# A change to a kernel

A Trainium2 kernel in Tile for eight cores. Each change is traced through the code before it is run; then its result is given, and at the end why.

## The inputs

From the reference program:

~~~python
D_MODEL = 1024
BATCH = 1
SEQ = 512
DEPTH = 2
N_META = 16
N_A_LAYERS = DEPTH // 2
N_B_LAYERS = DEPTH - N_A_LAYERS
POOL_WINDOWS = (2, 4, 8, 16)
POOL_GROUP = D_MODEL // len(POOL_WINDOWS)
SB_HEADS = 16
SB_HEAD_DIM = D_MODEL // SB_HEADS
Q_BLOCK = 128
PEER_HEADS = 8
PEER_N_KEYS = 128
PEER_N_EXPERTS = PEER_N_KEYS * PEER_N_KEYS
PEER_TOPK = 16
PEER_QUERY_DIM = 256
PEER_HALF = PEER_QUERY_DIM // 2
PEER_CHUNK = 16
EPS = 1e-6
kernel_name = "yoco_pool_stickbreak_peer"
_drawn_inputs = setup_float32
def setup_float32(seed: int = 0) -> dict:
    key = jax.random.key(0)
    ks = jax.random.split(key, 16)
    f = jnp.float32
    D = D_MODEL
    nrm = lambda k, shape, s: jax.random.normal(k, shape, f) * s
    return {
        "x": jax.random.normal(ks[0], (BATCH, SEQ, D), f),
        "meta_tokens": nrm(ks[1], (N_META, D), 1.0),
        "norm_mix": 1.0 + nrm(ks[2], (DEPTH, D), 0.02),
        "norm_ffn": 1.0 + nrm(ks[3], (DEPTH, D), 0.02),
        "pool_w": nrm(ks[4], (N_A_LAYERS, len(POOL_WINDOWS), POOL_GROUP, POOL_GROUP), POOL_GROUP ** -0.5),
        "pool_scale": 0.5 + nrm(ks[5], (N_A_LAYERS, D), 0.05),
        "kv_norm": 1.0 + nrm(ks[6], (D,), 0.02),
        "w_kv": nrm(ks[7], (D, 2 * D), D ** -0.5),
        "k_norm": 1.0 + nrm(ks[8], (SB_HEAD_DIM,), 0.02),
        "w_q": nrm(ks[9], (N_B_LAYERS, D, D), D ** -0.5),
        "q_norm": 1.0 + nrm(ks[10], (N_B_LAYERS, SB_HEAD_DIM), 0.02),
        "w_o": nrm(ks[11], (N_B_LAYERS, D, D), D ** -0.5),
        "peer_wq": nrm(ks[12], (DEPTH, D, PEER_HEADS * PEER_QUERY_DIM), D ** -0.5),
        "peer_keys": nrm(ks[13], (DEPTH, PEER_HEADS, 2, PEER_N_KEYS, PEER_HALF), PEER_HALF ** -0.5),
        "peer_u": nrm(ks[14], (DEPTH, PEER_N_EXPERTS, D), D ** -0.5),
        "peer_v": nrm(ks[15], (DEPTH, PEER_N_EXPERTS, D), 0.25),
    }
def setup_float32(seed=0):
    import zlib
    import numpy as np
    out = dict(_drawn_inputs(seed))
    spreads = {}
    factors = {'norm_mix': 2.785, 'kv_norm': 3.449, 'k_norm': 6.424, 'q_norm': 6.15}
    for name, (base, spread) in spreads.items():
        noise = np.random.default_rng([zlib.crc32(name.encode()), seed]).standard_normal(out[name].shape)
        drawn = base * np.exp(spread * noise) if base else spread * noise
        out[name] = __import__('jax').numpy.asarray(drawn.astype(out[name].dtype))
    for name, factor in factors.items():
        out[name] = (out[name] * factor).astype(out[name].dtype)
    return out
def setup_inputs():
    return {k: jnp.asarray(v).astype(jnp.bfloat16) for k, v in setup_float32(0).items()}
~~~

## The kernel

This version passes the check below. Parts that the changes do not touch are left out, as marked.

~~~python
import numpy as np
import ml_dtypes
import concourse.bass as bass
from concourse import mybir
BF = mybir.dt.bfloat16
F32 = mybir.dt.float32
U32 = mybir.dt.uint32
AF = mybir.ActivationFunctionType
OP = mybir.AluOpType
AX = mybir.AxisListType
GROUPS = [list(range(8))]
NEG = -30000.0
EPS = 1e-6
WINDOWS = (2, 4, 8, 16)
ROWN = [16, 8, 5, 4, 3, 2, 2, 2]
NCAND = 50
TIE = 1e-4
def input_shard_spec():
    core = ("core_a", "core_b", "hbm")
    return {
        "peer_u": (None, core, None),
        "peer_v": (None, core, None),
        "w_q": (None, None, core),
    }
def _band_tables():
    band = np.zeros((8, 96, 4, 66), np.float32)
    rc = np.zeros((8, 66, 4), np.float32)
    for r in range(8):
# ... lines 29 to 35 left out
        for c in range(66):
            pos = 16 + 64 * r + c if c < 64 else 2 * r + (c - 64)
            for g, w in enumerate(WINDOWS):
                cnt = min(pos + 1, w)
                for p in range(pos - cnt + 1, pos + 1):
                    band[r, rows[p], g, c] += 1.0
# ... lines 42 to 44 left out
def kernel(tc, ins, outs):
    from contextlib import ExitStack
    with ExitStack() as es:
        _body(tc, ins, outs, es)
def _body(tc, ins, outs, es):
# ... lines 50 to 59 left out
    dr = es.enter_context(tc.tile_pool(name="dr", bufs=2, space=bass.MemoryType.DRAM))
# ... lines 61 to 90 left out
    xin = wk.tile([96, 1024], BF, name="xin", tag="S1")
# ... lines 92 to 95 left out
    xown = wk.tile([66, 1024], BF, name="xown", tag="act")
    nc.sync.dma_start(out=xown[0:64, :], in_=x[0, bass.ds(pid * 64, 64), :])
    nc.sync.dma_start(out=xown[64:66, :], in_=meta[bass.ds(pid * 2, 2), :])
    cbt = consts.tile([128, 640], BF, name="cbt")
# ... lines 100 to 105 left out
    qs = consts.tile([128, 25], F32, name="qs")
    nc.gpsimd.dma_start(out=qs[:], in_=qs_d[:, :])
    qm = consts.tile([16, 49], F32, name="qm")
    nc.gpsimd.dma_start(out=qm[:], in_=qm_d[:, :])
    qsb = consts.tile([128, 17], BF, name="qsb")
    qmb = consts.tile([16, 17], BF, name="qmb")
    nc.gpsimd.tensor_copy(out=qsb[:], in_=qs[:, 0:17])
    nc.gpsimd.tensor_copy(out=qmb[:], in_=qm[:, 0:17])
    band = consts.tile([96, 4, 66], BF, name="band")
    nc.sync.dma_start(out=band[:], in_=band_d[bass.ds(pid, 1), :, :].rearrange("o p (g t) -> (o p) g t", g=4))
    rc = consts.tile([66, 4], F32, name="rc")
    nc.sync.dma_start(out=rc[:], in_=rc_d[bass.ds(pid, 1), :].rearrange("o (t g) -> (o t) g", g=4))
    mhalf = consts.tile([128, 1], F32, name="mhalf")
    nc.vector.memset(mhalf[:], -0.5)
    def bcast(ap1024, rows, name, tag):
        t = consts.tile([rows, 1024], BF, name=name, tag=tag)
        nc.gpsimd.dma_start(out=t[:], in_=ap1024.broadcast_to([rows, 1024]))
        return t
    g_mix0 = bcast(ins["norm_mix"][0:1, :], 96, "g_mix0", "gA")
    pw = wk.tile([128, 4, 2, 256], BF, name="pw", tag="split")
    nc.gpsimd.dma_start(out=pw[:], in_=ins["pool_w"][0].rearrange("g (k p) d -> p g k d", p=128))
    psc = wk.tile([66, 1024], BF, name="psc", tag="S2")
    nc.gpsimd.dma_start(out=psc[:], in_=ins["pool_scale"][0:1, :].broadcast_to([66, 1024]))
    g_ffn0 = bcast(ins["norm_ffn"][0:1, :], 66, "g_ffn0", "gC")
    def load_wq(layer, after=None, lazy=False):
        t = big.tile([128, 8, 2048], BF, name="wq", tag="wq")
        if after is not None:
            nc.gpsimd.tensor_copy(out=t[:, 0, 0:2048:512], in_=after[:, 0:4, 0, 0])
        src = ins["peer_wq"][layer].rearrange("(q d) n -> q d n", d=8)
        kt = wk.tile([128, 16, 128], BF, name="knat", tag="qT")
        nc.sync.dma_start(out=kt[:], in_=ins["peer_keys"][layer].rearrange("h p (m r) c -> (h p m) r c", r=16))
        def part(k):
            nc.sync.dma_start(out=t[:, :, 512 * k:512 * k + 512], in_=src[:, :, 512 * k:512 * k + 512])
        if lazy:
            return t, kt, part
        for k in range(4):
            part(k)
        return t, kt
    def load_v(layer, after=None):
        t = big.tile([128, 16, 1024], BF, name="vw")
        if after is not None:
            nc.gpsimd.tensor_copy(out=t[0:1, 0:16:4, 0:1], in_=after)
        src = ins["peer_v"][layer].rearrange("(i p) d -> p i d", p=128)
        for k in range(0, 16, 4):
            nc.sync.dma_start(out=t[:, k:k + 4, :], in_=src[:, k:k + 4, :])
        return t
    def load_u(layer, lazy=False):
        ut = big.tile([128, 4, 2048, 2], BF, name="ut", tag="ut")
        ut32 = ut[:].rearrange("q b e p -> q b (e p)").bitcast(F32)
        src = ins["peer_u"][layer].rearrange("(e r) (a f) -> a r e f", r=32, a=4)
        blocks = {}
        def part(k):
            t = blocks[k] = un.tile([128, 8, 256], BF, name="unat", tag="unat")
            for a in range(4):
                nc.sync.dma_start(out=t[32 * a:32 * a + 32, :, :], in_=src[a, :, 8 * k:8 * k + 8, :])
        def flip(k):
            t32 = blocks[k][:].rearrange("q e f -> q (e f)").bitcast(F32).rearrange("q (e c b) -> q e b c", e=8, b=4)
            o32 = ut32[:, :, 256 * k:256 * k + 256].rearrange("q b (e r) -> q e b r", e=8)
            for b in range(4):
                nc.vector.transpose(out=o32[:, :, b, :], in_=t32[:, :, b, :])
        if lazy:
            return ut, part, flip
        for k in range(8):
            part(k)
            flip(k)
        return ut
    def transpose_k(kt):
        t = wk.tile([128, 16, 128], BF, name="keysT", tag="keysT")
        tv = t[:].rearrange("c h n -> c (h n)").rearrange("c (q r) -> c r q", r=16)
        for b in range(2):
            p = ps.tile([128, 8, 128], BF, name="ps")
            for k in range(8):
                nc.tensor.transpose(p[:, k, :], kt[:, b * 8 + k, :], identb)
            nc.any.tensor_copy(out=tv[:, b * 8:(b + 1) * 8, :], in_=p[:])
        return t
    def rstd_of(src, rows, junk):
        ss = st.tile([rows, 1], F32, name="ss")
        nc.scalar.activation(junk[:], src, AF.Square, accum_out=ss[:])
        nc.vector.tensor_scalar(ss[:], ss[:], 1.0 / 1024, EPS, OP.mult, OP.add)
        r = st.tile([rows, 1], F32, name="rs")
        nc.gpsimd.tensor_tensor(out=r[:], in0=ss[:], in1=mhalf[0:rows, :], op=OP.pow)
        return r
    def rstd_sum(T, n=2):
        ss = st.tile([T, 1], F32, name="ss")
        nc.vector.reduce_sum(out=ss[:], in_=ssq[0:T, 0:n], axis=AX.X)
        nc.vector.tensor_scalar(ss[:], ss[:], 1.0 / 1024, EPS, OP.mult, OP.add)
        r = st.tile([T, 1], F32, name="rs")
        nc.gpsimd.tensor_tensor(out=r[:], in0=ss[:], in1=mhalf[0:T, :], op=OP.pow)
        return r
    def to_T(hn, T):
        p = ps.tile([128, 8, 128], BF, name="ps")
        for d in range(8):
            nc.tensor.transpose(p[:, d, 0:T], hn[:, d * 128:(d + 1) * 128], identb[0:T, 0:T])
        t = wk.tile([128, 8, T], BF, name="hnT", tag="hnT")
        nc.vector.tensor_copy(out=t[:], in_=p[:, :, 0:T])
        return t
    def allgather(dst, src, pattern="R p k t -> S p R k t"):
        with tc.collective(replica_groups=GROUPS, shared_outs=[dst], sems=1) as cc:
            (recv,) = cc.sems
            inc = cc.remote_dma_broadcast_einops(dst, src, remote_sem=recv, repeat=pattern)
            cc.wait_inc(recv, inc, acquire=[dst])
    def alltoall(dst, src, pattern="R p S f -> S p R f"):
        with tc.collective(replica_groups=GROUPS, shared_outs=[dst], sems=1) as cc:
            (recv,) = cc.sems
            inc = cc.remote_dma_broadcast_einops(dst, src, remote_sem=recv, rearrange=pattern)
            cc.wait_inc(recv, inc, acquire=[dst])
    u0, upart, flip = load_u(0, lazy=True)
    wq0, kn0, wpart = load_wq(0, lazy=True)
    for k in range(4):
        wpart(k)
    for k in range(8):
        upart(k)
    hn0 = wk.tile([96, 1024], BF, name="hn0", tag="hn")
    r0 = rstd_of(xin[:], 96, hn0)
    hf0 = wk.tile([96, 1024], F32, name="hf0", tag="qf")
    scratch = big.tile([96, 2, 1024], BF, name="vw")
    hl0 = scratch[:, 0]
    pooled = wk.tile([128, 2, 8, 66], BF, name="pooled", tag="hnT2")
    h = wk.tile([66, 1024], F32, name="h")
    ssq = wk.tile([66, 4], F32, name="ssq")
    hnj = wk.tile([66, 1024], BF, name="hnj", tag="rr")
    with tc.manual_schedule(engines={mybir.EngineType.PE, mybir.EngineType.DVE, mybir.EngineType.Activation}):
        pb, pm = {}, {}
        for s in range(7):
            if s < 4:
                g = s
                sl = slice(g * 256, g * 256 + 256)
                nc.vector.scalar_tensor_tensor(out=hf0[:, sl], in0=xin[:, sl], scalar=r0[:], in1=g_mix0[:, sl],
                                               op0=OP.mult, op1=OP.mult)
                nc.scalar.copy(hn0[:, sl], hf0[:, sl])
            if 1 <= s < 5:
                g = s - 1
                sl = slice(g * 256, g * 256 + 256)
                nc.vector.tensor_tensor(out=hl0[:, sl], in0=hf0[:, sl], in1=hn0[:, sl], op=OP.subtract)
                pb[g] = ps.tile([128, 2, 66], F32, name="ps")
                for k in range(2):
                    c0 = g * 256 + k * 128
                    nc.tensor.matmul(pb[g][:, k, :], lhsT=hn0[:, c0:c0 + 128], rhs=band[:, g, :], start=True, stop=False)
                    nc.tensor.matmul(pb[g][:, k, :], lhsT=hl0[:, c0:c0 + 128], rhs=band[:, g, :], start=False, stop=True)
                nc.scalar.copy(pooled[:, 0, 2 * g:2 * g + 2, :], pb[g][:])
            if 2 <= s < 6:
                g = s - 2
                nc.vector.tensor_tensor(out=pooled[:, 1, 2 * g:2 * g + 2, :], in0=pb[g][:],
                                        in1=pooled[:, 0, 2 * g:2 * g + 2, :], op=OP.subtract)
                pm[g] = ps.tile([66, 256], F32, name="ps")
                for k in range(4):
                    nc.tensor.matmul(pm[g][:], lhsT=pooled[:, k // 2, 2 * g + k % 2, :], rhs=pw[:, g, k % 2, :],
                                     start=(k == 0), stop=(k == 3))
            if s >= 3:
                g = s - 3
                sl = slice(g * 256, g * 256 + 256)
                tmp = st.tile([66, 256], F32, name="mixs")
                nc.vector.scalar_tensor_tensor(out=tmp[:], in0=pm[g][:], scalar=rc[:, g:g + 1], in1=psc[:, sl],
                                               op0=OP.mult, op1=OP.mult)
                eng = nc.gpsimd if g < 3 else nc.vector
                eng.tensor_tensor(out=h[:, sl], in0=tmp[:], in1=xown[:, sl], op=OP.add)
                nc.scalar.activation(hnj[:, sl], h[:, sl], AF.Square, accum_out=ssq[:, g:g + 1])
    early = transpose_k(kn0)
    todo = list(range(8))
    def turn(layer, n=1):
        for _ in range(n):
            if layer == 0 and todo:
                flip(todo.pop(0))
    def fold_load():
        gl = consts.tile([18, 128], BF, name="gl")
        nc.sync.dma_start(out=gl[0:8, :], in_=ins["norm_mix"][1].rearrange("(k p) -> k p", p=128))
        nc.sync.dma_start(out=gl[8:16, :], in_=ins["kv_norm"].rearrange("(k p) -> k p", p=128))
        for a in range(2):
            nc.sync.dma_start(out=gl[16:17, a * 64:a * 64 + 64], in_=ins["q_norm"][0:1, :])
            nc.sync.dma_start(out=gl[17:18, a * 64:a * 64 + 64], in_=ins["k_norm"][:].unsqueeze(0))
        wqk = wk.tile([128, 2, 8, 128], BF, name="wqk", tag="keysT")
        wva = wk.tile([128, 8, 128], BF, name="wva", tag="hnT2")
        wqa = [wqk[:, 0], wqk[:, 1], wva[:]]
        wkv = ins["w_kv"].rearrange("(k p) c -> p k c", p=128)
        nc.sync.dma_start(out=wqa[0], in_=ins["w_q"][0].rearrange("(k p) c -> p k c", p=128))
        nc.sync.dma_start(out=wqa[1], in_=wkv[:, :, bass.ds(pid * 128, 128)])
        nc.sync.dma_start(out=wqa[2], in_=wkv[:, :, bass.ds(pid * 128 + 1024, 128)])
        return gl, wqa
    def fold(gl, wqa):
        pg = ps.tile([128, 18], BF, name="ps")
        nc.tensor.transpose(pg[:], gl[:], identb[0:18, 0:18])
        gT = consts.tile([128, 18], F32, name="gT")
        nc.vector.tensor_copy(out=gT[:], in_=pg[:])
        gqk = consts.tile([128, 1], F32, name="gqk")
        nc.vector.tensor_tensor(out=gqk[:], in0=gT[:, 16:17], in1=gT[:, 17:18], op=OP.mult)
        for m in range(3):
            gb = gT[:, (0 if m == 0 else 8):(8 if m == 0 else 16)].unsqueeze(2).to_broadcast([128, 8, 128])
            nc.vector.tensor_tensor(out=wqa[m], in0=wqa[m], in1=gb, op=OP.mult)
        return wqa, gqk
    later = {}
    def peer(layer, h, T, wq, knat, utiles, vw, gffn, done):
        NT = 8 * T
        fine = layer == 0
        hn = wk.tile([T, 1024], BF, name="hn", tag="hn")
        r = rstd_sum(T, 4 if fine else 2)
        every = wk.tile([128, 8, 8, T], BF, name="every", tag="every")
        hnT = hnT2 = None
        if fine:
            hf = wk.tile([T, 1024], F32, name="hf", tag="qf")
            hl = scratch[0:T, 1]
            hnT2 = wk.tile([128, 2, 8, T], BF, name="hnT2", tag="hnT2")
            half = lambda x, y: x.rearrange("t (q d) -> t q d", d=8)[:, :, 4 * y:4 * y + 4]
            with tc.manual_schedule(engines={mybir.EngineType.PE, mybir.EngineType.DVE, mybir.EngineType.Activation}):
                p = [ps.tile([128, 8, 128], BF, name="ps") for _ in range(2)]
                def turned(s_, y):
                    src = (hn[:], hl)[s_]
                    for d in range(4 * y, 4 * y + 4):
                        nc.tensor.transpose(p[s_][:, d, 0:T], src[:, d:1024:8], identb[0:T, 0:T])
                for y in range(2):
                    nc.vector.scalar_tensor_tensor(out=half(hf[:], y), in0=half(h[0:T, :], y), scalar=r[:],
                                                   in1=half(gffn[0:T, :], y), op0=OP.mult, op1=OP.mult)
                    nc.scalar.copy(half(hn[:], y), half(hf[:], y))
                    turned(0, y)
                for y in range(2):
                    nc.vector.tensor_tensor(out=half(hl, y), in0=half(hf[:], y), in1=half(hn[:], y), op=OP.subtract)
                    turned(1, y)
                nc.scalar.copy(hnT2[:, 0], p[0][:, :, 0:T])
                nc.vector.tensor_copy(out=hnT2[:, 1], in_=p[1][:, :, 0:T])
            allgather(every[:], hnT2[:, 0])
        else:
            hnT = wk.tile([128, 8, T], BF, name="hnT", tag="hnT")
            nc.vector.scalar_tensor_tensor(out=hn[:], in0=h[0:T, :], scalar=r[:], in1=gffn[0:T, :], op0=OP.mult, op1=OP.mult)
            p = ps.tile([128, 8, 128], BF, name="ps")
# ... lines 329 to 331 left out
            allgather(every[:], hnT[:])
        keysT = early if fine else transpose_k(knat)
        with tc.manual_schedule(engines={mybir.EngineType.PE, mybir.EngineType.DVE, mybir.EngineType.Activation,
                                        mybir.EngineType.SP}):
            experts(layer, h, T, wq, keysT, utiles, vw, hnT, hnT2, every, done)
    def experts(layer, h, T, wq, keysT, utiles, vw, hnT, hnT2, every, done):
        fine = layer == 0
        ut = utiles
        act = wk.tile([128, 16, 8, T], BF, name="act", tag="act")
        wide = T == 64
        umm = {}
        made = []
        def unit():
            z = len(made)
            made.append(z)
            if wide:
                i, hf = z - z % 2, z % 2
                if hf == 0:
                    umm[0] = mm.tile([128, 2, 512], F32, name="mm")
                p = umm[0]
                for k in range(8):
                    nc.tensor.matmul(p[:, hf, :], lhsT=ut[:, k // 2, z * 128:(z + 1) * 128, k % 2],
                                     rhs=every[:, :, k, :], start=(k == 0), stop=(k == 7))
                if hf == 1:
                    nc.scalar.activation(act[:, i:i + 2, :, :].rearrange("j i r t -> j i (r t)"), p[:], AF.Gelu)
                return
            p = mm.tile([128, 2, 512], F32, name="mm")
            for hf in range(2):
                for k in range(8):
                    nc.tensor.matmul(p[:, hf, 0:264], lhsT=ut[:, k // 2, z * 128:(z + 1) * 128, k % 2],
                                     rhs=every[:, hf * 4:hf * 4 + 4, k, :], start=(k == 0), stop=(k == 7))
            nc.scalar.activation(act[:, z, :, :].rearrange("j (f r) t -> j f (r t)", f=2), p[:, :, 0:264], AF.Gelu)
        qT = wk.tile([128, 2, 2, 8, T], BF, name="qT", tag="qT")
        nt = 2 if fine else 1
        NQ = (T + 3) // 4
        sets = [(128, 4)] + ([(16, 1)] if fine else [])
        S = [wk.tile([128, 2, 4, 128], F32, name="S%d" % p_, tag="S%d" % p_) for p_ in (1, 2)]
        S = [[x[:, 0] for x in S], [x[:, 1] for x in S]]
        efs = [wk.tile([128, 4, 128], F32, name="e1f", tag="keysT"), wk.tile([128, 4, 128], F32, name="e2f", tag="qf")]
        es = [wk.tile([128, 2, 4, 128], BF, name="e1", tag="qT"), wk.tile([128, 2, 4, 128], BF, name="e2", tag="hn")]
        V = [[S[0]], [S[1]]]
        EF, EB = [efs], [es]
        if fine:
            mt = wk.tile([16, 1024], F32, name="mt", tag="split")
# ... lines 376 to 381 left out
            qz = wk.tile([128, 2, 2, 136], BF, name="qz")
            nc.gpsimd.memset(qz[:], 0.0)
        def query(p_, hb):
            p = ps.tile([128, 2, T], F32, name="ps")
            for hh in range(2):
                blk = (hb * 2 + hh) * 2 + p_
                for k in range(8 * nt):
                    nc.tensor.matmul(p[:, hh, :], lhsT=wq[:, k // nt, blk * 128:(blk + 1) * 128],
                                     rhs=hnT2[:, k % nt, k // nt, :] if fine else hnT[:, k, :],
                                     start=(k == 0), stop=(k == 8 * nt - 1))
            hs = slice(hb * 2, hb * 2 + 2)
            nc.scalar.copy(qT[:, 0, p_, hs, :], p[:])
            if fine:
                nc.vector.tensor_tensor(out=qT[:, 1, p_, hs, :], in0=p[:], in1=qT[:, 0, p_, hs, :], op=OP.subtract)
        def scores(p_):
            p = ps.tile([128, 4, 128], F32, name="ps")
            for hh in range(4):
                for hg in range(2):
                    hd = hg * 4 + hh
                    for s_ in range(nt):
                        nc.tensor.matmul(p[64 * hg:64 * hg + 64, hh, :], lhsT=qT[:, s_, p_, hd, 0:64],
                                         rhs=keysT[:, hd * 2 + p_, :], start=(s_ == 0), stop=(s_ == nt - 1))
            nc.scalar.copy(S[0][p_], p[:])
            if fine:
                for s_ in range(2):
                    nc.gpsimd.tensor_copy(out=qz[:, s_, p_, :].rearrange("c (h x) -> c h x", x=17)[:, :, 0:9:8],
                                          in_=qT[:, s_, p_, :, 64:66])
                pm = ps.tile([16, 128], F32, name="ps")
                for hd in range(8):
                    for s_ in range(2):
                        nc.tensor.matmul(pm[:], lhsT=qz[:, s_, p_, hd * 16:hd * 16 + 16], rhs=keysT[:, hd * 2 + p_, :],
                                         start=(hd + s_ == 0), stop=(hd + s_ == 8))
                nc.scalar.copy(V[0][1][p_], pm[:].unsqueeze(1))
        for hb in range(4):
            query(1, hb)
            if hb == 3:
                scores(1)
            query(0, hb)
        scores(0)
        turn(layer, 2)
        if fine:
            unit()
            unit()
        def small(shape, name, dt=F32):
            return [wk.tile([R, H] + shape, dt, name="%s%d" % (name, R)) for R, H in sets]
        v1, v2 = small([16], "v1"), small([16], "v2")
        x1, x2 = small([8], "x1", U32), small([8], "x2", U32)
        nm = [wk.tile([R, 2, H], F32, name="nm%d" % R) for R, H in sets]
        vs, xs = (v1, v2), (x1, x2)
        NS = range(len(sets))
        for p_ in (1, 0):
            for g in NS:
                for hd in range(sets[g][1]):
                    nc.vector.max(out=vs[p_][g][:, hd, 0:8], in_=V[0][g][p_][:, hd, :])
                nc.vector.tensor_scalar(nm[g][:, 1 - p_], vs[p_][g][:, :, 0], -1.0, None, OP.mult)
                for hd in range(sets[g][1]):
                    nc.scalar.activation(EF[g][p_][:, hd, :], V[0][g][p_][:, hd, :], AF.Exp, bias=nm[g][:, 1 - p_, hd:hd + 1])
        turn(layer)
        rr = wk.tile([128, NQ, 128], BF, name="rr", tag="rr")
        ed = dr.tile([2, T, 16, 128], BF, name="ed")
        if T % 4:
            nc.gpsimd.memset(rr[:, NQ - 1, :], 0.0)
        def ship(p_):
            ty = 1 - p_
            for g in NS:
                nc.scalar.copy(EB[g][p_][:, 0], EF[g][p_])
                nc.gpsimd.tensor_tensor(out=EB[g][p_][:, 1], in0=EF[g][p_], in1=EB[g][p_][:, 0], op=OP.subtract)
            for hg in range(2):
                nc.sync.dma_start(out=ed[ty, 0:64].rearrange("t (s h) j -> t s h j", s=2)[:, :, 4 * hg:4 * hg + 4, :],
                                  in_=es[p_][64 * hg:64 * hg + 64])
            if fine:
                for t in range(2):
                    nc.sync.dma_start(out=ed[ty, 64 + t].rearrange("(s h) j -> h s j", s=2), in_=mb[8 * t:8 * t + 8, p_])
        def fetch(p_):
            ty = 1 - p_
            for u in range(4):
                n = (T - u + 3) // 4
                sv = ed[ty, u:u + 4 * (n - 1) + 1:4, :, :]
                nc.sync.dma_start(out=rr[ty * 64 + u * 16:ty * 64 + u * 16 + 16, 0:n, :], in_=sv.rearrange("q r j -> r q j"))
        for g in NS:
            for hd in range(sets[g][1]):
                nc.vector.scalar_tensor_tensor(out=EF[g][0][:, hd, :], in0=V[0][g][0][:, hd, :], scalar=v1[g][:, hd, 3:4],
                                               in1=EF[g][0][:, hd, :], op0=OP.is_lt, op1=OP.mult)
        ship(1)
        ship(0)
        fetch(1)
        fetch(0)
        vw = vw(rr)
        if fine:
            unit()
        for p_ in (1, 0):
            for g in NS:
                for hd in range(sets[g][1]):
                    nc.vector.match_replace(out=V[1][g][p_][:, hd, :], in_to_replace=vs[p_][g][:, hd, 0:8],
                                            in_values=V[0][g][p_][:, hd, :], imm_value=-3e38)
            for g in NS:
                for hd in range(sets[g][1]):
                    nc.vector.max(out=vs[p_][g][:, hd, 8:16], in_=V[1][g][p_][:, hd, :])
        turn(layer)
        for _ in range(4 if fine else 5):
            unit()
        cand = small([NCAND], "cand")
        ca, cb = small([NCAND], "ca"), small([NCAND], "cb")
        best = small([24], "best")
        turn(layer)
        off = 0
        for a, n in enumerate(ROWN):
            for g in NS:
                R, H = sets[g]
                nc.vector.tensor_tensor(out=cand[g][:, :, off:off + n], in0=v2[g][:, :, 0:n],
                                        in1=v1[g][:, :, a:a + 1].to_broadcast([R, H, n]), op=OP.add)
            off += n
        for g in NS:
            R, H = sets[g]
            nc.vector.tensor_tensor(out=cand[g][:, :, off:off + 8], in0=v1[g][:, :, 8:16],
                                    in1=v2[g][:, :, 0:1].to_broadcast([R, H, 8]), op=OP.add)
        each = [(g, hd) for g in NS for hd in range(sets[g][1])]
        for step, (src, dst) in enumerate(((cand, ca), (ca, cb), (cb, None))):
            for g, hd in each:
                nc.vector.max(out=best[g][:, hd, 8 * step:8 * step + 8], in_=src[g][:, hd, :])
            if dst is not None:
# ... lines 503 to 506 left out
        pk = [wk.tile([R, 2, 3, H, 4], F32, name="pk%d" % R) for R, H in sets]
        for g in NS:
            R, H = sets[g]
# ... lines 510 to 520 left out
            nc.vector.tensor_tensor(out=pk[g][:, :, 0], in0=pk[g][:, :, 0],
                                    in1=nm[g][:].unsqueeze(3).to_broadcast([R, 2, H, 4]), op=OP.add)
            nc.vector.tensor_scalar(pk[g][:, :, 0], pk[g][:, :, 0], 1.0, None, OP.min)
            nc.scalar.activation(d1[g][:], d1[g][:], AF.Exp)
            nc.scalar.activation(pk[g][:, :, 0:2], pk[g][:, :, 0:2], AF.Exp)
        turn(layer)
        for p_ in (1, 0):
            for g in NS:
                for hd in range(sets[g][1]):
                    nc.vector.max_index(out=xs[p_][g][:, hd, :], in_max=vs[p_][g][:, hd, 0:8], in_values=V[0][g][p_][:, hd, :])
        pkm = [(wk.tile([128, 2, 8, 16], F32, name="pkm", tag="S1"), wk.tile([128, 2, 2, 8, 16], BF, name="pkb", tag="hnT"))]
        if fine:
            pkm.append((wk.tile([16, 2, 32, 4], F32, name="pkm", tag="S2"), wk.tile([16, 2, 2, 32, 4], BF, name="pkb16", tag="hnT2")))
        for g in NS:
            R, H = sets[g]
            for ty, xx in ((0, x1), (1, x2)):
                nc.vector.tensor_copy(out=pk[g][:, ty, 2], in_=xx[g][:, :, 0:4])
            nc.vector.reduce_sum(out=z[g][:], in_=d1[g][:], axis=AX.X)
            nc.vector.reciprocal(out=z[g][:], in_=z[g][:])
            nc.vector.tensor_tensor(out=pk[g][:, :, 1], in0=pk[g][:, :, 1],
                                    in1=z[g][:].unsqueeze(1).unsqueeze(3).to_broadcast([R, 2, H, 4]), op=OP.mult)
            nc.vector.memset(pk[g][:, 1, 1, :, 3:4], 0.0)
            turn(layer, g)
            M, q_ = (8, qs) if g == 0 else (32, qm)
            eng = nc.vector if g == 0 else nc.gpsimd
            mk = q_[:, 17:17 + M].unsqueeze(1).unsqueeze(3)
            eng.tensor_tensor(out=pkm[g][0][:], in0=pk[g][:, :, 0].rearrange("t y h a -> t y (h a)").unsqueeze(2).to_broadcast([R, 2, M, 4 * H]),
                              in1=mk.to_broadcast([R, 2, M, 4 * H]), op=OP.mult)
            for ty in range(2):
                eng.tensor_tensor(out=pkm[g][1][:, ty],
                                  in0=pk[g][:, ty, 1:3].rearrange("t k h a -> t k (h a)").unsqueeze(2).to_broadcast([R, 2, M, 4 * H]),
                                  in1=mk.to_broadcast([R, 2, M, 4 * H]), op=OP.mult)
        pkT = wk.tile([128, 2, 3, NQ], F32, name="pkT")
        def spread():
            pT = ps.tile([128, 6, 20], F32, name="ps")
            for ty in range(2):
                for k in range(3):
                    for g in NS:
                        w = pkm[g][0][:, ty] if k == 0 else pkm[g][1][:, ty, k - 1]
                        m = ((qs, qsb) if g == 0 else (qm, qmb))[k > 0]
                        nc.tensor.matmul(pT[:, 3 * ty + k, 0:NQ], lhsT=w.rearrange("t u m -> t (u m)"), rhs=m[:, 0:NQ],
                                         start=(g == 0), stop=(g == len(sets) - 1))
            nc.vector.tensor_copy(out=pkT[:].rearrange("q y k n -> q (y k) n"), in_=pT[:, :, 0:NQ])
        GG = big.tile([128, 2, 8 * 16 * T], BF, name="GG", tag="wq")
        HT = (0, 32, T)
        gview = [[GG[:, y, 128 * HT[x]:128 * HT[x + 1]].rearrange("j (c i t) -> j c i t", c=8, i=16) for x in range(2)]
                 for y in range(2)]
        Es, DO = {}, {}
        def prep(c):
            n = min(4, NQ - 4 * c)
            for ty in range(2):
                pp = ps.tile([128, 4, 128], F32, name="ps")
                nc.tensor.matmul(pp[:, 0:n, :], lhsT=sel[ty * 64:ty * 64 + 64, :], rhs=rr[ty * 64:ty * 64 + 64, 4 * c:4 * c + n, :],
                                 start=True, stop=True)
                E = ch.tile([128, 4, 128], F32, name="E%d" % ty)
                nc.scalar.copy(E[:, 0:n, :], pp[:, 0:n, :])
                Es[c, ty] = E
        def factors(c):
            n = min(4, NQ - 4 * c)
            for ty in range(2):
                O = ch.tile([128, 4, 128], BF, name="O%d" % ty)
                for q in range(n):
                    qq = 4 * c + q
                    nc.vector.tensor_scalar(O[:, q, :], iota, pkT[:, ty, 2, qq:qq + 1], pkT[:, ty, 1, qq:qq + 1],
                                            OP.is_equal, OP.mult)
                DO[c, ty] = O
            for ty in range(2):
                D = ch.tile([128, 4, 128], BF, name="D%d" % ty)
                for q in range(n):
                    qq = 4 * c + q
                    nc.vector.scalar_tensor_tensor(out=D[:, q, :], in0=Es[c, ty][:, q, :], scalar=pkT[:, ty, 0, qq:qq + 1],
                                                   in1=Es[c, ty][:, q, :], op0=OP.is_ge, op1=OP.mult)
                DO[c, ty] = (D, DO[c, ty])
        def gates(c):
            n = min(4, NQ - 4 * c)
            (D0, O0), (D1, O1) = DO[c, 0], DO[c, 1]
            for u in range(4):
                m = len([q for q in range(n) if (c * 4 + q) * 4 + u < T])
                if m == 0:
                    continue
                up = slice(32 * u, 32 * u + 32)
                pG = ps.tile([128, 4, 128], F32, name="ps")
                for q in range(m):
                    nc.tensor.matmul(pG[:, q, :], lhsT=D0[up, q, :], rhs=O0[up, q, :], start=True, stop=False,
                                     tile_position=(32 * u, 0))
                    nc.tensor.matmul(pG[:, q, :], lhsT=O1[up, q, :], rhs=D1[up, q, :], start=False, stop=True,
                                     tile_position=(32 * u, 0))
                x = 0 if c < 2 else 1
                t0 = c * 16 + u - HT[x]
                nc.scalar.copy(gview[0][x][:, :, :, t0:t0 + 4 * (m - 1) + 1:4].rearrange("j c i t -> j t (c i)"), pG[:, 0:m, :])
        def send(x):
            alltoall(GG[:, 1, 128 * HT[x]:128 * HT[x + 1]].rearrange("j (r f) -> j r f", r=8),
                     GG[:, 0, 128 * HT[x]:128 * HT[x + 1]].rearrange("j (c f) -> j c f", c=8))
        def weigh(x, i):
            nc.vector.tensor_tensor(out=act[:, i:i + 4, :, HT[x]:HT[x + 1]], in0=act[:, i:i + 4, :, HT[x]:HT[x + 1]],
                                    in1=gview[1][x][:, :, i:i + 4, :].rearrange("j r i t -> j i r t"), op=OP.mult)
        NC = (NQ + 3) // 4
        base = 9 if fine else 6
        steps = {base: [spread, lambda: prep(0)]}
        place = [base + 2 + min(c, 3) for c in range(NC)]
        for c in range(NC):
            steps.setdefault(place[c], []).append(
                lambda c=c: (factors(c), prep(c + 1) if c + 1 < NC else None, gates(c)))
            if c == 1:
                steps[place[c]].append(lambda: send(0))
        early = [z for z in range(0, 12, 4)]
        steps[place[3]].append(lambda: send(1))
        steps[place[3]].append(lambda: [weigh(0, i) for i in early])
        for z in range(len(made), 16):
            if z == 12:
                turn(layer)
            unit()
            for f in steps.pop(z, []):
                f()
        for z in sorted(steps):
            for f in steps[z]:
                f()
        weigh(0, 12)
        for i in range(0, 16, 4):
            weigh(1, i)
        if fine:
            later[2] = fold_load()
            later[0] = load_u(1)
        YY = big.tile([128, 2, 4, 8, 2, T], BF, name="YY", tag="wq")
        ys, yr = YY[:, 0], YY[:, 1]
        def values(pc):
            p = [mm.tile([128, 2, 512], F32, name="mm") for _ in range(2)]
            for dd in range(2):
                d = 2 * pc + dd
                for hf in range(1 if wide else 2):
                    for i in range(16):
                        if wide:
                            nc.tensor.matmul(p[dd][:, 0, :], lhsT=vw[:, i, d * 128:(d + 1) * 128],
                                             rhs=act[:, i, :, :], start=(i == 0), stop=(i == 15))
                        else:
                            nc.tensor.matmul(p[dd][:, hf, 0:264], lhsT=vw[:, i, d * 128:(d + 1) * 128],
                                             rhs=act[:, i, hf * 4:hf * 4 + 4, :], start=(i == 0), stop=(i == 15))
                if wide:
                    nc.scalar.copy(ys[:, pc, :, dd, :], p[dd][:, 0, :].rearrange("p (r t) -> p r t", r=8))
                else:
                    for hf in range(2):
                        nc.scalar.copy(ys[:, pc, hf * 4:hf * 4 + 4, dd, :], p[dd][:, hf, 0:264].rearrange("p (r t) -> p r t", r=4))
            alltoall(yr[:, pc].rearrange("p r k t -> p r (k t)"), ys[:, pc].rearrange("p r k t -> p r (k t)"))
        def total(pc):
            p = ps.tile([T, 2, 128], F32, name="ps")
            for dd in range(2):
                for s in range(8):
                    nc.tensor.matmul(p[:, dd, :], lhsT=yr[:, pc, s, dd, :], rhs=identb, start=(s == 0), stop=(s == 7))
            sl = slice(pc * 256, pc * 256 + 256)
            done(pc, sl, p[:].rearrange("t a b -> t (a b)"))
        values(0)
        if fine:
            later[1] = fold(*later[2])
        for pc in range(1, 4):
            values(pc)
            total(pc - 1)
        total(3)
    hn1 = wk.tile([66, 1024], BF, name="hn", tag="hn")
    def add0(pc, sl, p):
        nc.vector.tensor_tensor(out=h[:, sl], in0=h[:, sl], in1=p, op=OP.add)
        nc.scalar.activation(hn1[:, sl], h[:, sl], AF.Square, accum_out=ssq[:, pc:pc + 1])
    peer(0, h, 66, wq0, kn0, u0, lambda rr: load_v(0, rr[64:65, 0:4, 0:1]), g_ffn0, add0)
    wqa, gqk = later[1]
    nc.scalar.preload_act_table_set("natural_log_exp_and_others")
    hn = wk.tile([66, 1024], BF, name="hn", tag="hn")
# ... lines 686 to 688 left out
    every = wk.tile([128, 8, 8, 66], BF, name="every", tag="every")
    allgather(every[:], hnT[:])
    wo = wk.tile([128, 8, 1024], BF, name="wo", tag="act")
# ... lines 692 to 695 left out
    att = wk.tile([128, 2592], BF, name="att", tag="rr")
# ... lines 697 to 699 left out
    vm = wk.tile([16, 128], BF, name="vm")
    qkp = mm.tile([128, 2, 512], F32, name="mm")
    kmp = ps.tile([128, 512], F32, name="ps")
    nrm = wk.tile([128, 1040], F32, name="nrm", tag="S1")
    parts = []
    for wi, p, rf, n, o in ((1, qkp[:, 0, :], lambda k: every[:, :, k, 0:64], 512, 16),
# ... lines 706 to 709 left out
        sq = wk.tile([128, 512], BF, name="qsq", tag=("S2", "hn")[len(parts) % 2])
        nc.scalar.activation(sq[:, 0:n], p, AF.Square)
        p2 = ps.tile([128, 512], F32, name="ps")
        nc.tensor.matmul(p2[:, 0:n], lhsT=blk64, rhs=sq[:, 0:n], start=True, stop=True)
        nc.vector.tensor_scalar(nrm[:, o:o + n], p2[:, 0:n], EPS, None, OP.add)
        parts.append((p, n, o, kTn[:, o:o + n] if wi else qTn, 1.0 if wi else gqk[:]))
    nc.scalar.activation(nrm[:], nrm[:], AF.Ln)
    nc.scalar.activation(nrm[:], nrm[:], AF.Exp, scale=-0.5)
    for p, n, o, dst, gain in parts:
        nc.vector.scalar_tensor_tensor(out=dst, in0=p, scalar=gain, in1=nrm[:, o:o + n], op0=OP.mult, op1=OP.mult)
    for lo_, n, rf in ((16, 512, lambda k: every[:, :, k, 0:64]), (0, 16, lambda k: every[:, :, k, 64:66])):
        p = ps.tile([128, 512], F32, name="ps")
        for k in range(8):
            nc.tensor.matmul(p[:, 0:n], lhsT=wqa[2][:, k, :], rhs=rf(k), start=(k == 0), stop=(k == 7))
        nc.scalar.copy(vT[:, lo_:lo_ + n], p[:, 0:n])
    pv = ps.tile([128, 5, 128], BF, name="ps")
    for b in range(4):
# ... lines 727 to 730 left out
    for b in (3, 2, 1, 0):
        po = ps.tile([128, 128], F32, name="ps")
        for hd in range(2):
# ... lines 734 to 737 left out
            zx = mm.tile([128, 2, 512], F32, name="mm")
# ... lines 739 to 742 left out
            kc = wk.tile([128, 1060], F32, name="kc", tag=("S1", "S2")[alt])
# ... lines 744 to 749 left out
            w = wk.tile([128, 528], BF, name="w", tag=("split", "qf")[alt])
            nc.vector.tensor_tensor(out=w[:, 0:nk], in0=cum[:, 1:nk + 1], in1=cum[:, 0:nk], op=OP.subtract)
            pw_ = ps.tile([128, 5, 128], BF, name="ps")
            wT = st.tile([128, 5, 128], BF, name="wT", tag="wT")
# ... lines 754 to 762 left out
    orc = wk.tile([128, 8, 64], BF, name="orc")
    alltoall(orc[:], oT.rearrange("p (s t) -> p s t", s=8))
    hn1 = wk.tile([66, 1024], BF, name="hn", tag="hn")
    for hf in range(2):
        p = ps.tile([64, 512], F32, name="ps")
        sl = slice(hf * 512, hf * 512 + 512)
        for k in range(8):
            nc.tensor.matmul(p[:], lhsT=orc[:, k, :], rhs=wo[:, k, sl], start=(k == 0), stop=(k == 7))
        nc.vector.tensor_tensor(out=h[0:64, sl], in0=h[0:64, sl], in1=p[:], op=OP.add)
        nc.scalar.activation(hn1[0:64, sl], h[0:64, sl], AF.Square, accum_out=ssq[0:64, hf:hf + 1])
    g_ffn1 = bcast(ins["norm_ffn"][1:2, :], 66, "g_ffn1", "gA")
    allh = big.tile([64, 4, 8, 256], BF, name="allh", tag="ut")
    ho = wk.tile([64, 4, 256], BF, name="ho", tag="S2")
    def add1(pc, sl, p):
        nc.vector.tensor_tensor(out=ho[:, pc, :], in0=h[0:64, sl], in1=p, op=OP.add)
        allgather(allh[:, pc], ho[:, pc, :], "R p f -> S p R f")
        nc.sync.dma_start(out=out[0, :, sl].rearrange("(r t) d -> t r d", t=64), in_=allh[:, pc])
    peer(1, h, 64, wq1, kn1, later[0], lambda rr: v1_, g_ffn1, add1)
~~~

## The check

Each version is built for the chip and then run in the instruction-level simulator with its race detector on. The run must end, and the outputs must be finite and agree with the reference within bounds. A version can fail by a data race, a semaphore race, a deadlock, NaN or inf, wrong values, a read of memory that it has not written, or a refusal by the build. The simulator fills memory that was never written with NaN and refuses most reads of bytes that still belong to an earlier tile. Tile gives a tile its slot at its first write; tiles of one tag take their slots in the order in which the code first writes them, while other ready work may be reordered; a deadlock over slots is found when the kernel is built. The race detector takes semaphore waits and drains, with what follows from them, as order. Queue order serves between TensorE's matmuls and transposes, except in the row-tile case below; on another engine it does not order a compute instruction's write after an earlier compute instruction's read, whatever the distance. It also counts as data races, when nothing orders them, two engines on one PSUM bank and 32-partition quadrant, reads included; two matmuls from different row tiles of one tiling mode into one bank and quadrant; and two Pool instructions in which different Q7 cores both read or both write the same 16 partitions, the cores being counted from each operand's start partition. A wait on an engine's compute instruction covers its earlier compute instructions. Most reads of SBUF or PSUM bytes last written under another tensor's name are refused, padding included.

## Change 1, to the kernel above

~~~diff
--- before.py
+++ after.py
@@ -213,7 +213,7 @@
     wq0, kn0, wpart = load_wq(0, lazy=True)
     for k in range(4):
         wpart(k)
-    for k in range(8):
+    for k in range(3):
         upart(k)
     hn0 = wk.tile([96, 1024], BF, name="hn0", tag="hn")
     r0 = rstd_of(xin[:], 96, hn0)
@@ -265,7 +265,10 @@
     def turn(layer, n=1):
         for _ in range(n):
             if layer == 0 and todo:
-                flip(todo.pop(0))
+                k = todo.pop(0)
+                flip(k)
+                if k + 3 < 8:
+                    upart(k + 3)
     def fold_load():
         gl = consts.tile([18, 128], BF, name="gl")
         nc.sync.dma_start(out=gl[0:8, :], in_=ins["norm_mix"][1].rearrange("(k p) -> k p", p=128))
@@ -412,16 +415,6 @@
                         nc.tensor.matmul(pm[:], lhsT=qz[:, s_, p_, hd * 16:hd * 16 + 16], rhs=keysT[:, hd * 2 + p_, :],
                                          start=(hd + s_ == 0), stop=(hd + s_ == 8))
                 nc.scalar.copy(V[0][1][p_], pm[:].unsqueeze(1))
-        for hb in range(4):
-            query(1, hb)
-            if hb == 3:
-                scores(1)
-            query(0, hb)
-        scores(0)
-        turn(layer, 2)
-        if fine:
-            unit()
-            unit()
         def small(shape, name, dt=F32):
             return [wk.tile([R, H] + shape, dt, name="%s%d" % (name, R)) for R, H in sets]
         v1, v2 = small([16], "v1"), small([16], "v2")
@@ -429,14 +422,15 @@
         nm = [wk.tile([R, 2, H], F32, name="nm%d" % R) for R, H in sets]
         vs, xs = (v1, v2), (x1, x2)
         NS = range(len(sets))
-        for p_ in (1, 0):
+        def maxes(p_):
             for g in NS:
                 for hd in range(sets[g][1]):
                     nc.vector.max(out=vs[p_][g][:, hd, 0:8], in_=V[0][g][p_][:, hd, :])
                 nc.vector.tensor_scalar(nm[g][:, 1 - p_], vs[p_][g][:, :, 0], -1.0, None, OP.mult)
+        def exps(p_):
+            for g in NS:
                 for hd in range(sets[g][1]):
                     nc.scalar.activation(EF[g][p_][:, hd, :], V[0][g][p_][:, hd, :], AF.Exp, bias=nm[g][:, 1 - p_, hd:hd + 1])
-        turn(layer)
         rr = wk.tile([128, NQ, 128], BF, name="rr", tag="rr")
         ed = dr.tile([2, T, 16, 128], BF, name="ed")
         if T % 4:
@@ -458,16 +452,32 @@
                 n = (T - u + 3) // 4
                 sv = ed[ty, u:u + 4 * (n - 1) + 1:4, :, :]
                 nc.sync.dma_start(out=rr[ty * 64 + u * 16:ty * 64 + u * 16 + 16, 0:n, :], in_=sv.rearrange("q r j -> r q j"))
+        for hb in range(4):
+            query(1, hb)
+        scores(1)
+        query(0, 0)
+        maxes(1)
+        query(0, 1)
+        turn(layer)
+        query(0, 2)
+        turn(layer)
+        exps(1)
+        query(0, 3)
+        scores(0)
+        turn(layer)
+        ship(1)
+        unit()
+        maxes(0)
+        exps(0)
         for g in NS:
             for hd in range(sets[g][1]):
                 nc.vector.scalar_tensor_tensor(out=EF[g][0][:, hd, :], in0=V[0][g][0][:, hd, :], scalar=v1[g][:, hd, 3:4],
                                                in1=EF[g][0][:, hd, :], op0=OP.is_lt, op1=OP.mult)
-        ship(1)
         ship(0)
         fetch(1)
         fetch(0)
         vw = vw(rr)
-        if fine:
+        for _ in range(5 if fine else 4):
             unit()
         for p_ in (1, 0):
             for g in NS:
@@ -478,12 +488,9 @@
                 for hd in range(sets[g][1]):
                     nc.vector.max(out=vs[p_][g][:, hd, 8:16], in_=V[1][g][p_][:, hd, :])
         turn(layer)
-        for _ in range(4 if fine else 5):
-            unit()
         cand = small([NCAND], "cand")
         ca, cb = small([NCAND], "ca"), small([NCAND], "cb")
         best = small([24], "best")
-        turn(layer)
         off = 0
         for a, n in enumerate(ROWN):
             for g in NS:
@@ -540,7 +547,6 @@
             nc.vector.tensor_tensor(out=pk[g][:, :, 1], in0=pk[g][:, :, 1],
                                     in1=z[g][:].unsqueeze(1).unsqueeze(3).to_broadcast([R, 2, H, 4]), op=OP.mult)
             nc.vector.memset(pk[g][:, 1, 1, :, 3:4], 0.0)
-            turn(layer, g)
             M, q_ = (8, qs) if g == 0 else (32, qm)
             eng = nc.vector if g == 0 else nc.gpsimd
             mk = q_[:, 17:17 + M].unsqueeze(1).unsqueeze(3)
@@ -550,6 +556,7 @@
                 eng.tensor_tensor(out=pkm[g][1][:, ty],
                                   in0=pk[g][:, ty, 1:3].rearrange("t k h a -> t k (h a)").unsqueeze(2).to_broadcast([R, 2, M, 4 * H]),
                                   in1=mk.to_broadcast([R, 2, M, 4 * H]), op=OP.mult)
+        turn(layer)
         pkT = wk.tile([128, 2, 3, NQ], F32, name="pkT")
         def spread():
             pT = ps.tile([128, 6, 20], F32, name="ps")
@@ -615,9 +622,9 @@
             nc.vector.tensor_tensor(out=act[:, i:i + 4, :, HT[x]:HT[x + 1]], in0=act[:, i:i + 4, :, HT[x]:HT[x + 1]],
                                     in1=gview[1][x][:, :, i:i + 4, :].rearrange("j r i t -> j i r t"), op=OP.mult)
         NC = (NQ + 3) // 4
-        base = 9 if fine else 6
+        base = 10 if fine else 6
         steps = {base: [spread, lambda: prep(0)]}
-        place = [base + 2 + min(c, 3) for c in range(NC)]
+        place = [base + (1 if fine else 2) + min(c, 3) for c in range(NC)]
         for c in range(NC):
             steps.setdefault(place[c], []).append(
                 lambda c=c: (factors(c), prep(c + 1) if c + 1 < NC else None, gates(c)))
@@ -627,11 +634,11 @@
         steps[place[3]].append(lambda: send(1))
         steps[place[3]].append(lambda: [weigh(0, i) for i in early])
         for z in range(len(made), 16):
-            if z == 12:
-                turn(layer)
             unit()
             for f in steps.pop(z, []):
                 f()
+            if z in (base + 1, base + 2):
+                turn(layer)
         for z in sorted(steps):
             for f in steps[z]:
                 f()
@@ -645,21 +652,16 @@
         ys, yr = YY[:, 0], YY[:, 1]
         def values(pc):
             p = [mm.tile([128, 2, 512], F32, name="mm") for _ in range(2)]
+            n = [8 * (HT[x + 1] - HT[x]) for x in range(2)]
+            for x in range(2):
+                for dd in range(2):
+                    d = 2 * pc + dd
+                    for i in range(16):
+                        nc.tensor.matmul(p[dd][:, x, 0:n[x]], lhsT=vw[:, i, d * 128:(d + 1) * 128],
+                                         rhs=act[:, i, :, HT[x]:HT[x + 1]], start=(i == 0), stop=(i == 15))
             for dd in range(2):
-                d = 2 * pc + dd
-                for hf in range(1 if wide else 2):
-                    for i in range(16):
-                        if wide:
-                            nc.tensor.matmul(p[dd][:, 0, :], lhsT=vw[:, i, d * 128:(d + 1) * 128],
-                                             rhs=act[:, i, :, :], start=(i == 0), stop=(i == 15))
-                        else:
-                            nc.tensor.matmul(p[dd][:, hf, 0:264], lhsT=vw[:, i, d * 128:(d + 1) * 128],
-                                             rhs=act[:, i, hf * 4:hf * 4 + 4, :], start=(i == 0), stop=(i == 15))
-                if wide:
-                    nc.scalar.copy(ys[:, pc, :, dd, :], p[dd][:, 0, :].rearrange("p (r t) -> p r t", r=8))
-                else:
-                    for hf in range(2):
-                        nc.scalar.copy(ys[:, pc, hf * 4:hf * 4 + 4, dd, :], p[dd][:, hf, 0:264].rearrange("p (r t) -> p r t", r=4))
+                for x in range(2):
+                    nc.scalar.copy(ys[:, pc, :, dd, HT[x]:HT[x + 1]], p[dd][:, x, 0:n[x]].rearrange("p (r t) -> p r t", r=8))
             alltoall(yr[:, pc].rearrange("p r k t -> p r (k t)"), ys[:, pc].rearrange("p r k t -> p r (k t)"))
         def total(pc):
             p = ps.tile([T, 2, 128], F32, name="ps")
~~~

### Trace

1. Hunks in order.
- Pre-load: `upart` runs for k = 0..2 instead of 0..7 (pool `un`, name `unat`).
- `turn`: flips k, then calls `upart(k + 3)` if below 8 (SP DMAs, `blocks`).
- `experts`: the query/scores/turn/unit block moves below `fetch`. The max and exp loops become `maxes(p_)` and `exps(p_)`.
- New interleave: `ship(1)` precedes the `is_lt` mask. One `unit()` follows it, and 5 (fine) or 4 follow the fetches.
- Later units and turns: the 4/5 units are removed, as are the turn before `off = 0` and `turn(layer, g)`. One turn is added after the `pkm` loop.
- Placement: `base` 10 for fine, `place` offset 1 for fine. The turn at z == 12 becomes turns after z = base+1 and base+2.
- `values`: split by token half x, using `HT`, with both `mm` tiles open.

2. Are there still eight flips in layer 0? In order: after `query(0, 1)`, after `query(0, 2)`, after `scores(0)`, after the second max pass, before `max_index`, after `pkm`, after z = 11 and after z = 12. That is k = 0..7, each exactly once. `len(made)` is 1 + 5 = 6, so z = 11 and 12 lie in `range(6, 16)`. In layer 1 `turn` does nothing, since `layer == 0` is required.

3. Does every unit read flipped bytes? `flip(k)` writes expert columns 256k..256k+255, and unit z reads 128z..128z+127, so it needs flip z//2. Units 0..5 need flips 0..2, all written before `ship(1)`. Units 6,7 need flip 3; 8,9 need flip 4; 10,11 need flip 5; all three flips precede the loop. Unit 12 needs flip 6, which the turn at the end of z = 11 writes. Unit 14 needs flip 7, written after z = 12. Units 13 and 15 follow the same flips. No unit reads an unwritten part of `ut`.

4. Does each flip have its block? Flips 0, 1, 2 use the pre-loads. The first turn calls `upart(3)`, the second `upart(4)`, the third `upart(5)`, the fourth `upart(6)`, the fifth `upart(7)`. `flip(3)` is in the fourth turn, after `upart(3)`. `flip(7)` comes three turns after `upart(7)`. Each `blocks[k]` is filled by four DMAs covering partitions 0..127 under the name that `flip` reads.

5. Can the `un` slots deadlock? The pool's count is in left-out lines. With three slots, `upart(3)` takes the slot of block 0, whose only reader is `flip(0)`, one line earlier on DVE. With more slots it need not wait. The old code asked for eight blocks before any flip, so the new demand is never larger at any point.

6. SP is in program order inside the block, so `upart(3..5)` stand ahead of the `ship(1)` DMAs. Could SP hold something that `flip` needs? `flip(0)` waits for block 0 and, by DVE order, for `maxes(1)`, which waits for `scores(1)`. Those need `wq0`, `keysT` and `hnT2`, all issued before the block. `upart(6)` stands behind `load_v`, which waits for the fetches through `rr`, and they wait for the ships. Every one of these precedes it in the code. The dependence runs backwards only, and no cycle forms.

7. Slots of the reused tags under the new order. `e2f` (tag `qf`) is first written by `exps(1)`, after `hf` is finished with. `e2` (tag `hn`) is first written by `ship(1)`, after the transposes of `hn`. `e1f` shares tag `keysT` with the keys still read by `scores(0)`. Is it written too early? `exps(0)` follows `scores(0)`, so the key reads come first. `e1` (tag `qT`) is written by `ship(0)`, also after `scores(0)` and its copies into `qz`. `exps(1)` touches neither `keysT` nor `qT`. The meta views of `mt` are built in left-out lines.

8. Values through `maxes` and `exps`. `maxes(1)` writes `v2` columns 0..7 and `nm[:, 0]`; `exps(1)` reads `nm[:, 0]` and `V[0][g][1]`. `maxes(0)` writes `nm[:, 1]` before `exps(0)`. The mask alters only `EF[g][0]`, using `v1[..., 3:4]`, so `ship(1)` before it sends the same bytes as before. `ship(0)` still follows the mask. `ed` and `rr` are defined above the first call. Both halves of `ed` are written before their fetches.

9. PSUM pressure of the interleave. In layer 0 each query's `ps` tile is released by an ACT copy and a DVE subtract. DVE order is subtract 0, `maxes(1)`, subtract 1, flip 0, subtract 2, flip 1, subtract 3, flip 2. ACT has `exps(1)` after the copy of `query(0, 2)`, and it waits for `maxes(1)`, two queries back. Nothing waits for a later release. The `rr` memset on Pool moves earlier; it covers every partition from 0 and needs only `hnj` released.

10. Steps map. Fine: NQ = 17, NC = 5, place = 11, 12, 13, 14, 14. `steps[10]` is spread and `prep(0)`. `send(0)` runs at 12 after `gates(1)`. At 14 the order is c = 3, c = 4, `send(1)`, then `weigh(0, 0/4/8)`, with units up to 14 already made. Layer 1: made is 1 + 4 = 5, base 6, place 8..11, as before. The wide pair still opens with z = 0 and closes with z = 1, and no other `mm` tile falls between them.

11. `values`, shapes. HT = (0, 32, T), so n = [256, 272] for T = 66 and [256, 256] for T = 64. The rhs is `act[:, i, :, 0:32]`, 8 × 32 columns, or 8 × 34 for x = 1; both are under 512. `p[dd][:, x, :]` is 2048 bytes apart in x, so each group has its own bank and `start` clears no other group. A group's 16 matmuls are consecutive. The TensorE page of the Trainium skill says matmuls complete in program order.

12. `values`, output. The copies reshape (r t) with r = 8 into `ys[:, pc, :, dd, HT[x]:HT[x + 1]]`. The two ranges cover 0..T with no gap, so `alltoall` sends only written bytes. The fp32 PSUM source is legal for ScalarE.

13. Is holding both `mm` tiles open a deadlock? x = 0 writes `p[0]` then `p[1]`, and x = 1 returns to `p[0]`, so two slots are needed together. One slot would hang; two or more suffice. The count is in left-out lines. Each tile takes 2 of 8 banks. The printed lines show no single-slot limit, and the old list already named two tiles. The next call's `p[0]` waits only for copies already in ACT's queue.

14. Weighing. Flip and unit order, block loads, tag reuse and the output split all close on printed lines. The riskiest new access is unit 12 reading columns written by `flip(6)`, closed by `if z in (base + 1, base + 2): turn(layer)` at z = 11. What remains open is the hidden `mm` slot count. The forecast is a pass.

Verdict before the run: it passes the check (chance of passing: 86 in 100).

### Result

The version passed the check.

## Why change 1 passed

A near version read memory that it had not written, or went out of bounds:

~~~text
concourse.bass_interp.WorkerFailure: Worker process crashed during simulation: 1 (exit code 1), 2 (exit code 1), 3 (exit code 1), 4 (exit code 1), 5 (exit code 1), 6 (exit code 1), 7 (exit code 1), 8 (exit code 1)
Worker 1 raised RuntimeError: Attempt to read data for sbuf tensor ut_153 (id: 20) accessed memory that's uninitialized
(The other workers' errors are in this exception's `raised`, and on stderr.)
~~~

From that version to this one:

~~~diff
--- before.py
+++ after.py
@@ -557,4 +557,5 @@
                                   in0=pk[g][:, ty, 1:3].rearrange("t k h a -> t k (h a)").unsqueeze(2).to_broadcast([R, 2, M, 4 * H]),
                                   in1=mk.to_broadcast([R, 2, M, 4 * H]), op=OP.mult)
+        turn(layer)
         pkT = wk.tile([128, 2, 3, NQ], F32, name="pkT")
         def spread():
@@ -635,8 +636,8 @@
         for z in range(len(made), 16):
             unit()
-            if z >= base and z % 2 == 0:
-                turn(layer)
             for f in steps.pop(z, []):
                 f()
+            if z in (base + 1, base + 2):
+                turn(layer)
         for z in sorted(steps):
             for f in steps[z]:
~~~

The place most easily broken is the spread of `flip` over the units. `flip(k)` writes expert columns 256k to 256k+255 of `ut`, and unit z reads from 128z, so it needs `flip(z//2)`. By code order, five turns precede the `pkm` loop (flips 0 to 4), and `turn(layer)` after that loop writes flip 5. Units 6 to 11 of the loop need flips 3 to 5. `if z in (base + 1, base + 2): turn(layer)`, with `base` 10, writes flip 6 after unit 11 and flip 7 after unit 12, ahead of units 12 and 14.

The near version lacks the turn after `pkm` and turns when `z >= base and z % 2 == 0`, after `unit()`. Flip 5 then comes after unit 10, which reads columns 1280 to 1407 of `ut`. Flips 6 and 7 likewise follow units 12 and 14, which need them. The message names `ut_153` as uninitialized; it names no unit, so unit 10 as the first is likely, by the code order. The deciding rule is the check's and the message's: a matmul's read of bytes never written is refused.

In `values`, each half x has its own bank within `p[dd]`, and the copies cover 0 to T.

On a chip. No chip run of this version is shown, and a pass in the simulator leaves that open.

The trace in hindsight. The forecast was right. Steps 2 and 3 decided it: eight flips, each ahead of its unit, recounted and correct. Step 3 already covers unit 10 with flips 3 to 5 ahead of the loop, where the near version likely broke first; step 14 named unit 12, whose flip was also late there. Steps 5 and 13 rested on left-out pool counts, and step 7 on the unseen views of `mt`. The pass settles that the `un` and `mm` slots suffice in the build and that `mt` raises no fault in the simulator. A one-slot `mm` pool is not run.

To carry over. When writes that fill a tile in parts are spread between the units that read it, count the parts written before each unit, including whether the fill stands before or after the read in the same loop trip.
